# A change to a kernel

A Trainium2 kernel in Tile. Each change is traced through the code before it is run; then its result is given, and at the end why.

## The inputs

From the reference program:

~~~python
D_MODEL = 1024
BATCH = 1
SEQ = 2048
DEPTH = 2
DEC_BATCH = 8
DEC_SEQ = 1
PAST_LEN = 2048
PAGE_SIZE = 128
N_A_LAYERS = DEPTH // 2
N_B_LAYERS = DEPTH - N_A_LAYERS
E_A = D_MODEL
GROUP_CH = 16
N_GROUPS = E_A // GROUP_CH
P_STATE = 64
N_HEADS = 16
HEAD_DIM = D_MODEL // N_HEADS
E_B = N_HEADS * HEAD_DIM
Q_BLOCK = 128
SB_BIAS_INIT = -7.0
EPS = 1e-6
kernel_name = 'yoco_s5_stickbreak_decoder_step'
F32 = jnp.float32
~~~

The reference program's inputs, by name, type and shape:

~~~text
x_prompt: float32 [1, 2048, 1024]
x_sample: float32 [8, 1, 1024]
c_prompt: float32 [1, 1024]
c_sample: float32 [8, 1024]
state_ssm_re: float32 [1, 8, 64, 64]
state_ssm_im: float32 [1, 8, 64, 64]
cache_k: float32 [160, 128, 16, 64]
cache_v: float32 [160, 128, 16, 64]
page_table: int32 [8, 16]
g_pre_a: float32 [1, 1024]
g_post_a: float32 [1, 1024]
w_mod_a: float32 [1, 1024, 3072]
b_mod_a: float32 [1, 3072]
w_in_a: float32 [1, 1024, 2048]
lam_re: float32 [1, 64, 64]
lam_im: float32 [1, 64, 64]
log_dt: float32 [1, 64]
bmat_re: float32 [1, 64, 64, 16]
bmat_im: float32 [1, 64, 64, 16]
cmat_re: float32 [1, 64, 16, 64]
cmat_im: float32 [1, 64, 16, 64]
d_skip: float32 [1, 1024]
w_glu: float32 [1, 1024, 1024]
b_glu: float32 [1, 1024]
w_out_a: float32 [1, 1024, 1024]
g_kv: float32 [1024]
w_mod_kv: float32 [1024, 2048]
b_mod_kv: float32 [2048]
w_kv: float32 [1024, 2048]
g_pre_b: float32 [1, 1024]
g_post_b: float32 [1, 1024]
w_mod_b: float32 [1, 1024, 3072]
b_mod_b: float32 [1, 3072]
w_in_b: float32 [1, 1024, 2048]
sb_bias: float32 [1, 16]
w_out_b: float32 [1, 1024, 1024]
~~~

## The kernel

This version passes the check below. Parts that the changes do not touch are left out, as marked.

~~~python
from contextlib import ExitStack
import numpy as np
import concourse.bass as bass
import concourse.tile as tile
from concourse import mybir
FT = mybir.dt.float32
FR = mybir.dt.float32r
BF = mybir.dt.bfloat16
I32 = mybir.dt.int32
AF = mybir.ActivationFunctionType
OP = mybir.AluOpType
PSUM = bass.MemoryType.PSUM
DRAM = bass.MemoryType.DRAM
D = 1024
SEQ = 2048
NS = 8
NG = 64
GC = 16
PS = 64
NH = 16
HD = 64
PG = 128
NPG = 16
KT = 8
NGP = NG // 2
# ... lines 26 to 31 left out
class Kern:
    def __init__(self, tc, ins, outs, scr):
        self.tc, self.nc, self.I, self.O, self.scr = tc, tc.nc, ins, outs, scr
    def mm(self, out, lhsT, rhs, start, stop):
        self.nc.tensor.matmul(out, lhsT, rhs, start=start, stop=stop, skip_group_check=True)
    def tr(self, out, in_):
        n = in_.shape[0]
        b = in_.start_partition()
        self.nc.tensor.transpose(out, in_, self.idf[b:b + n, b:b + n])
    def rsqrt(self, pool, ss, n, m, tag):
# ... lines 42 to 47 left out
        for _ in range(3):
            nc.vector.scalar_tensor_tensor(t, y, -0.5, y, OP.mult, OP.mult)
            nc.vector.tensor_tensor(t, t, v, OP.mult)
            nc.vector.scalar_tensor_tensor(y, t, 1.5, y, OP.add, OP.mult)
        return y
    def pool(self, ctx, name, bufs=1, side="left"):
        return ctx.enter_context(self.tc.tile_pool(name=name, bufs=bufs, side=side, reuse_waits="tile"))
    def run(self, stop=99):
        with ExitStack() as ctx:
            self.ctx = ctx
            tc = self.tc
            self.cp = ctx.enter_context(tc.tile_pool(name="cp", bufs=1))
            with tc.tile_pool(name="ps", bufs=2, space=PSUM) as self.ps:
                self.nC = 2
                self.consts()
                self.rp = ctx.enter_context(tc.tile_pool(name="rp", bufs=3))
# ... lines 64 to 68 left out
                    self.phase_a2()
                    if stop <= 2:
                        return
                    self.phase_b1()
            if stop <= 3:
                return
# ... lines 75 to 80 stand in the diff
                if stop <= 4:
                    return
                self.phase_b3()
    def consts(self):
        nc, cp = self.nc, self.cp
# ... lines 86 to 89 left out
        sel = cp.tile([128, 32], FT, name="sel")
        sel2 = cp.tile([128, 32], FT, name="sel2")
        nc.vector.tensor_add(sel, self.idf[:, 0:32], self.idf[:, 32:64])
        nc.vector.tensor_add(sel2, self.idf[:, 64:96], self.idf[:, 96:128])
        nc.vector.tensor_add(sel, sel, sel2)
        self.sel = sel
        self.sel4 = cp.tile([128, 4], FT, name="sel4")
        nc.vector.tensor_reduce(self.sel4, self.idf.rearrange("p (a b) -> p a b", a=4), axis=mybir.AxisListType.X, op=OP.add)
# ... lines 98 to 103 left out
        self.zero = cp.tile([128, 1], FT, name="zero")
        nc.vector.memset(self.zero, 0.0)
        self.one = cp.tile([128, 1], FT, name="one")
        nc.vector.memset(self.one, 1.0)
    def psA(self):
        return self.ps.tile([128, 512], FT, tag="A", name="psA")
    def psB(self):
        return self.ps.tile([128, 2, 512], FT, tag="B", name="psB")
    def psC(self):
        return self.ps.tile([128, 512], FT, tag="C", name="psC", bufs=self.nC)
    def psZ(self):
        return self.ps.tile([128, 512], FT, tag="Z", name="psZ", bufs=3)
# ... lines 116 to 129 left out
    def silu_c(self, pool):
# ... lines 131 to 134 left out
        sg = pool.tile([72, 128], FT, name="csig")
        nc.scalar.activation(sg, c, AF.Tanh, scale=0.5)
# ... lines 137 to 143 left out
    def mod_wide(self, pool, w, c0, width, kparts):
# ... lines 145 to 148 left out
        for q in range(kparts):
            wt = pool.tile([128, step, width], FT, tag="mw", name="mw", bufs=4)
            nc.sync.dma_start(wt, dram(w, q * step * 128 * ncols + c0, [[ncols, 128], [128 * ncols, step], [1, width]]))
            for s in range(step):
                k = q * step + s
                g = k % 4
                self.mm(p[32 * g:32 * g + 32, :], self.cT[:, k, :], wt[:, s, :], k < 4, k >= 4)
        m = pool.tile([128, width], FT, tag="msb", name="msb")
        nc.scalar.activation(m, p, AF.Copy)
        nf = width // 128
        p = self.psC()
        for f in range(nf):
            self.mm(p[:, f * 9:(f + 1) * 9], m[:, f * 128:(f + 1) * 128], self.sel[:, 0:9], True, True)
        return p[:, :9 * nf].rearrange("p (f n) -> p f n", n=9)
    def mod_finish(self, p, dst, f0, nf, b_mod, g, one):
        nc = self.nc
        d = dst[:, f0:f0 + nf, :]
        sh = [128, nf, 9]
        nc.vector.tensor_add(d, p, self.vT[:, b_mod + f0:b_mod + f0 + nf, None].to_broadcast(sh))
        if g is not None:
            gg = self.vT[:, g + f0:g + f0 + nf, None].to_broadcast(sh)
            nc.vector.scalar_tensor_tensor(d, d, one, gg, OP.add, OP.mult)
    def mod_tiles(self, kind, n):
        return [self.cp.tile([128, KT, 9], FT, name=f"mod_{kind}{i}") for i in range(n)]
    def mods_later(self, pool, todo):
        nc = self.nc
        jobs = [(j, f) for j in todo for f in range(KT)]
        def load(j, f):
            w, c0 = j[0], j[1]
            ncols = w.shape[-1]
            ts = []
            for q in range(2):
                t = pool.tile([128, 4, 128], FT, tag="mw", name="mw", bufs=3)
# ... lines 182 to 188 stand in the diff
                nxt = load(*jobs[i + 1])
            p = self.psC()[:, :128]
# ... lines 191 to 210 stand in the diff
        n = [0]
        def t(shape=(128, NGP), dt=FT):
            n[0] += 1
            return pool.tile(list(shape), dt, name=f"s5t{n[0]}", tag=f"s5t{n[0]}")
        lam = t((96, 128))
# ... lines 216 to 219 left out
        V.tensor_copy(lam[64:96].rearrange("p (a b) -> p a b", a=2), ldt[:, :, None].to_broadcast([32, 2, 64]))
        p = self.psB()[:, 0]
        self.tr(p[:, :96], lam)
# ... lines 223 to 226 left out
        def rnd(x, scale):
            k = t()
            V.tensor_scalar(k, x, scale, MAGIC, OP.mult, OP.add)
            V.tensor_scalar(k, k, MAGIC, None, OP.subtract)
            return k
        def expf(x):
# ... lines 233 to 235 left out
            V.scalar_tensor_tensor(r, k, -0.693359375, xc, OP.mult, OP.add)
            V.scalar_tensor_tensor(r, k, 2.12194440e-4, r, OP.mult, OP.add)
# ... lines 238 to 264 left out
        f4, q4, f2, odd, sg, d1, d2 = t(), t(), t(), t(), t(), t(), t()
# ... lines 266 to 277 left out
        W = t((128, 2, NGP))
# ... lines 279 to 310 left out
        def raw(src):
            st = pool.tile([32, 2048], FT, tag="s5raw", name="s5raw", bufs=2)
            nc.scalar.dma_start(st, dram(src, 0, [[2048, 32], [1, 2048]]))
            return st
        for ri, nm in enumerate(("cmat_re", "cmat_im")):
            st = pool.tile([32, 16, 2, 64], FT, tag="s5raw", name="s5raw", bufs=2)
# ... lines 317 to 323 left out
        for ri, nm in enumerate(("bmat_re", "bmat_im")):
            st = raw(I[nm]).rearrange("q (m c) -> q c m", c=16)
# ... lines 326 to 384 left out
        self.h0S = self.s5c.tile([128, NS, NG], FT, name="h0S")
        p = self.psB()[:, 0]
        for a in range(4):
            st = pool.tile([128, 128], FT, tag="s5h", name="s5h", bufs=2)
# ... lines 389 to 396 left out
        for g2 in range(2):
# ... lines 398 to 404 left out
    def s5_prep(self, gp):
        nc, sp = self.nc, self.sp
        V, G = nc.vector, nc.gpsimd
# ... lines 408 to 412 left out
        B = P[:, 18:50].rearrange("p (r c) -> p r c", r=2)
# ... lines 414 to 418 left out
        V.tensor_mul(u1, B[:, :, None, :].to_broadcast(sh), apr[:, None, 0:8, None].to_broadcast(sh))
        V.tensor_mul(u2, B[:, ::-1][:, :, None, :].to_broadcast(sh), api[:, None, 0:8, None].to_broadcast(sh))
        G.tensor_sub(EP[:, 0], u1[:, 0], u2[:, 0])
        G.tensor_add(EP[:, 1], u1[:, 1], u2[:, 1])
# ... lines 423 to 425 left out
        V.tensor_mul(x1, w[:, :, None, :].to_broadcast(sh), vr[:, None, :, None].to_broadcast(sh))
        V.tensor_mul(x2, w[:, ::-1][:, :, None, :].to_broadcast(sh), vi[:, None, :, None].to_broadcast(sh))
        G.tensor_sub(tab[:, 0], x1[:, 0], x2[:, 0])
        G.tensor_add(tab[:, 1], x1[:, 1], x2[:, 1])
# ... lines 430 to 432 left out
        V.tensor_mul(t1, C[:, :, None, :].to_broadcast(sh), apr[:, None, :, None].to_broadcast(sh))
        V.tensor_mul(t2, C[:, ::-1][:, :, None, :].to_broadcast(sh), api[:, None, :, None].to_broadcast(sh))
        for g2 in range(2):
            s = slice(g2 * 64, g2 * 64 + 64)
            G.tensor_add(F9[0:64, g2], t1[s, 0], t2[s, 0])
            G.tensor_sub(F9[64:128, g2], t1[s, 1], t2[s, 1])
        return gp, P, EP, tab, F9
    def s5_first(self, gp, P, EP, tab, F9):
        nc, sp = self.nc, self.sp
# ... lines 442 to 448 stand in the diff
        nc.sync.dma_start(U[0:16, :, 264:272], us)
        wE = tile_([128, 2, 128], "wE", 2)
        p = self.psC()
        for ri in range(2):
            self.tr(p[:, ri * 128:(ri + 1) * 128], EP[:, ri].rearrange("p j c -> p (j c)"))
        nc.scalar.activation(wE, p[:, :256].rearrange("p (r m) -> p r m", r=2), AF.Copy)
        p = self.psC()
        for g2 in range(2):
            self.mm(p[g2 * 32:g2 * 32 + 32, :128], P[:, 148 + g2 * 16:180 + g2 * 16], F9[:, g2, 0:8, :], True, True)
        kt = tile_([64, 128], "kt")
        nc.scalar.activation(kt, p[:64, :128], AF.Copy)
        V.scalar_tensor_tensor(kt[:, 0:16], self.dmask, self.dcol[:, gp:gp + 1], p[:64, 0:16], OP.mult, OP.add)
        T = tile_([128, 2, 128], "T", 2)
        for g2 in range(2):
            g = 2 * gp + g2
            nc.sync.dma_start(dram(self.kpad, g * 3840 + 112, [[240, 16], [1, 128]]), kt[g2 * 32:g2 * 32 + 16])
        for g2 in range(2):
            g = 2 * gp + g2
            nc.sync.dma_start(T[:, g2], dram(self.kpad, g * 3840, [[16, 8], [240, 16], [1, 128]]))
        tabf = tab.rearrange("p r a b -> p r (a b)")
        e = self.psB()
        for ri in range(2):
            for g2 in range(2):
                self.mm(e[g2 * 64:g2 * 64 + 64, ri, :272], wE[:, ri, g2 * 64:g2 * 64 + 64], U[:, g2], True, True)
        nc.scalar.activation(self.esamp[:, :, gp, :], e[:, :, 264:272], AF.Copy)
        c_ = tabf[:, 0:1].to_broadcast([128, 2, 256])
        s_ = tabf[:, 1:2].to_broadcast([128, 2, 256])
# ... lines 476 to 478 left out
        G.tensor_add(d[:, 0], A[:, 0], Bt[:, 0])
        G.tensor_sub(d[:, 1], A[:, 1], Bt[:, 1])
        sg = tile_([128, 2, 256], "A", 2)
        r8 = P[:, 146:147].to_broadcast([128, 256])
        for ri in range(2):
            V.tensor_tensor_scan(sg[:, ri], r8, d[:, ri], 0.0, OP.mult, OP.add)
        A2, B2 = tile_([128, 2, 256], "B", 2), tile_([128, 2, 256], "d")
# ... lines 486 to 497 stand in the diff
        return gp, T, U, F9, S
    def s5_second(self, gp, T, U, F9, S):
        nc, sp = self.nc, self.sp
        yg = sp.tile([128, 2, 272], FT, tag="yg", name="yg", bufs=2)
        for g2 in range(2):
            g = 2 * gp + g2
            y = self.psC()[:, :272]
            self.mm(y, T[:, g2], U[:, g2], True, False)
            self.mm(y, F9[:, g2, 1:9, :], S[:, g2], False, True)
            nc.scalar.activation(yg[:, g2], y, AF.Gelu_apprx_tanh)
            nc.sync.dma_start(dram(self.ygT, g * 16 * NC1, [[256, 8], [NC1, 16], [1, 256]]), yg[:, g2, 0:256])
        nc.sync.dma_start(dram(self.ygT, gp * 32 * NC1 + SEQ, [[NC1, 16], [16 * NC1, 2], [1, 8]]),
                          yg[0:16, :, 256:264])
    def s5_states(self, pool):
        nc, O = self.nc, self.O
        p = self.psC()
        self.tr(p[:64, :128], self.fin.rearrange("p r q -> p (r q)"))
# ... lines 515 to 519 left out
        for ri, nm in enumerate(("state_ssm_re", "state_ssm_im")):
            st = pool.tile([128, 2, 128], FT, tag="sst", name="s5h")
            nc.sync.dma_start(st, dram(self.I[nm], 0, [[128, 128], [16384, 2], [1, 128]]))
            p = self.psC()
# ... lines 524 to 530 left out
        for ri, nm in enumerate(("s_ssm_re", "s_ssm_im")):
# ... lines 532 to 538 left out
            st = pool.tile([128, 2, 128], FT, tag="sst", name="sst")
            nc.scalar.activation(st, p[:, :256].rearrange("p (a b) -> p a b", a=2), AF.Copy)
            nc.sync.dma_start(dram(O[nm], 0, [[128, 128], [16384, 2], [1, 128]]), st)
    def split_w(self, pool, w, ncols, c0, width):
        nc = self.nc
        hi = pool.tile([128, KT, width], FR, tag="wh", name="wh", bufs=2)
        lo = pool.tile([128, KT, width], FR, tag="wl", name="wl", bufs=2)
        for q in range(2):
            raw = self.rp.tile([128, 4, width], FT, tag="wraw", name="wraw")
# ... lines 548 to 559 left out
    def x_block(self, xp, cb):
        nc, I = self.nc, self.I
        xt = []
# ... lines 563 to 574 left out
    def h_block(self, xp, cb, xt, sc, sh):
        nc = self.nc
        hi, lo = self.h[cb]
# ... lines 578 to 588 left out
    def phase_a1(self):
# ... lines 590 to 596 left out
        with ExitStack() as c1:
# ... lines 598 to 604 left out
            W = lambda slot: self.split_w(wp, I["w_in_a"], 2 * D, slot * 128, 128)
            with ExitStack() as c2:
                early = self.pool(c2, "early")
                xp = self.pool(c2, "xp", side="right")
                sc, sh = self.mod_tiles("a", 2)
                with ExitStack() as c3:
# ... lines 611 to 614 left out
                    for f in range(2):
                        self.mod_finish(self.mod_wide(mp, I["w_mod_a"], f * 512, 512, 4), sh, f * 4, 4, b, None, 0)
                        self.mod_finish(self.mod_wide(mp, I["w_mod_a"], D + f * 512, 512, 4), sc, f * 4, 4, b + 8, g, 1.0)
                        if f == 0:
                            xt = self.x_block(xp, 0)
                            w = [W(0), W(1)]
                self.h_block(xp, 0, xt, sc, sh)
                with ExitStack() as c3:
                    xq = self.pool(c3, "xq", side="right")
                    xt = self.x_block(xq, 1)
# ... lines 625 to 629 left out
            with ExitStack() as c2:
                xp = self.pool(c2, "xp2", side="right")
# ... lines 632 to 646 left out
        for c0, n in (((0, 512),) if cb < 3 else ((0, 256), (256, 264))):
# ... lines 648 to 663 left out
    def linears(self, wp, ep, w):
        I = self.I
        W = lambda slot: self.split_w(wp, I["w_in_a"], 2 * D, slot * 128, 128)
# ... lines 667 to 670 left out
        units = self.s5_units()
        gp = 0
# ... lines 673 to 680 left out
        for _ in units:
            pass
    def s5_units(self):
        a = self.s5_prep(0)
        prev = None
        for gp in range(NGP):
            nxt = self.s5_prep(gp + 1) if gp + 1 < NGP else None
# ... lines 688 to 693 left out
    def linears_tail(self, wp, ep):
        I = self.I
# ... lines 696 to 700 left out
    def sample_cols(self, pool, xs, sc, sh, hhi, hlo, cols, extra=None):
# ... lines 702 to 710 left out
        for s_, b_, hi, lo in ([(sc, sh, hhi, hlo)] + ([extra] if extra else [])):
# ... lines 712 to 716 left out
    def stage_w(self, slot, w, ncols, c0):
# ... lines 718 to 722 left out
        self.W[slot] = his, los
        def load():
            for k in range(KT):
                for a in range(2):
                    raw = self.rp.tile([128, 512], FT, tag="wraw", name="wraw")
                    nc.sync.dma_start(raw, dram(w, k * 128 * ncols + c0 + a * 512, [[ncols, 128], [1, 512]]))
                    s = slice(a * 512, a * 512 + 512)
                    nc.scalar.activation(his[k][:, s], raw, AF.Copy)
                    (nc.gpsimd if k % 2 else nc.vector).tensor_sub(los[k][:, s], raw, his[k][:, s].bitcast(FT))
                    yield
        return load()
    def load_w(self, *a):
        for _ in self.stage_w(*a):
            pass
    def fm_r(self, out, whi, wlo, c, hhi, hlo):
        n = 3 * KT
        i = 0
        for k in range(KT):
            for a, b in ((whi, hhi), (whi, hlo), (wlo, hhi)):
                self.mm(out, a[k][:, c], b[:, k], i == 0, i == n - 1)
                i += 1
    def tm_r(self, out, M, hhi, hlo, cols, whi, wlo):
        n = 3 * KT
        i = 0
        for k in range(KT):
            for a, b in ((hhi, whi), (hhi, wlo), (hlo, whi)):
                for h in range(2):
                    self.mm(out[h][:M], a[:, k, cols], b[k][:, h * 512:h * 512 + 512], i == 0, i == n - 1)
                i += 1
    def out_proj(self, xpool, M, yhi, ylo, cols, whi, wlo, x_src, G, dst):
        nc = self.nc
        if self.nC == 2:
# ... lines 755 to 761 stand in the diff
        ss = xpool.tile([128, 2], FT, tag="ss", name="ss")[:M]
        for h in range(2):
            jk = xpool.tile([128, 512], BF, tag="jk", name="jk")[:M]
            nc.scalar.activation(jk, p[h][:M], AF.Square, accum_out=ss[:, h:h + 1])
        nc.vector.tensor_add(ss[:, 0:1], ss[:, 0:1], ss[:, 1:2])
        rs = self.rsqrt(xpool, ss[:, 0:1], M, 1, "rs")
        for h in range(2):
            c = slice(h * 512, h * 512 + 512)
            xo = xpool.tile([128, 512], FT, tag="xo", name="xo")[:M]
            nc.vector.scalar_tensor_tensor(xo, p[h][:M], rs, G[:M, c], OP.mult, OP.mult)
            (nc.vector if h else nc.gpsimd).tensor_add(x[:, c], x[:, c], xo)
        nc.sync.dma_start(dst, x)
    def phase_a2(self):
        nc, tc, I = self.nc, self.tc, self.I
        self.W = {}
        with ExitStack() as c2:
            xp = self.pool(c2, "a2x", side="right")
            yp = self.pool(c2, "a2y", side="right")
            gp = self.pool(c2, "a2g", side="right")
            rp = self.pool(c2, "a2r", side="right")
# ... lines 782 to 785 left out
            mods = self.mods_later(rp, [
                (wa, 2 * D, ga, o["b_mod_a"] + 16, o["g_post_a"], 0.0, self.gD[0]),
                (wb, 0, self.mb[1], o["b_mod_b"], None, 0.0, None),
                (wb, D, self.mb[0], o["b_mod_b"] + 8, o["g_pre_b"], 1.0, None),
                (wk, 0, self.mkv[1], o["b_mod_kv"], None, 0.0, None),
                (wk, D, self.mkv[0], o["b_mod_kv"] + 8, o["g_kv"], 1.0, None),
                (wb, 2 * D, gb, o["b_mod_b"] + 16, o["g_post_b"], 0.0, self.gD[1])])
            for i, _ in enumerate(self.stage_w("w0", I["w_glu"], D, 0)):
                if i % 2:
                    next(mods)
            Ga = xp.tile([128, D], FT, name="Ga")
            nc.sync.dma_start(Ga, dram(self.gD, 0, [[0, 128], [1, D]]))
            bg = self.vo["b_glu"]
            def gate_in(H, jj):
                n = 264 if (H, jj) == (0, 0) else 256
                hi = gp.tile([128, KT, 264], FR, tag="ghi", name="ghi")
                lo = gp.tile([128, KT, 264], FR, tag="glo", name="glo")
                ts = []
                for k in range(KT):
                    t = gp.tile([128, 264], FT, tag="yg", name="yg", bufs=8)
                    self.load_cols(t, self.ygT, k, H, jj)
                    nc.scalar.activation(hi[:, k, :n], t[:, :n], AF.Copy)
                    nc.vector.tensor_sub(lo[:, k, :n], t[:, :n], hi[:, k, :n].bitcast(FT))
                    ts.append(t)
                return hi, lo, ts
            todo = [(H, jj) for H in range(2) for jj in range(4)]
            g = gate_in(0, 0)
            self.load_w("w1", I["w_out_a"], D, 0)
            for c, (H, jj) in enumerate(todo):
                n = 264 if c == 0 else 256
                yhi = yp.tile([128, KT, 264], FR, tag="yhi", name="yhi")
                ylo = yp.tile([128, KT, 264], FR, tag="ylo", name="ylo")
                hi, lo, ts = g
                for f in range(KT):
                    z = yp.tile([128, 264], FT, tag="z", name="z", bufs=2)
                    self.load_cols(z, self.zT, f, H, jj)
                    p = self.psA()[:, :n]
                    self.fm_r(p, *self.W["w0"], slice(f * 128, f * 128 + 128), hi[:, :, :n], lo[:, :, :n])
                    sg = yp.tile([128, 264], FT, tag="sg", name="sg")[:, :n]
                    nc.scalar.activation(sg, p, AF.Sigmoid, bias=self.vT[:, bg + f:bg + f + 1])
# ... lines 826 to 835 left out
                for q in range(2):
                    off = (H * 1024 + 2 * jj + q) * D
                    rows = [[8 * D, 128], [1, D]]
                    self.out_proj(xp, 128, yhi, ylo, slice(q * 128, q * 128 + 128), *self.W["w1"],
                                  dram(I["x_prompt"], off, rows), Ga, dram(self.x1, off, rows))
                if c == 0:
                    gs = xp.tile([128, D], FT, tag="x", name="gsr", bufs=2)[:8]
                    nc.sync.dma_start(gs, self.gD[0, 1:9])
                    self.out_proj(xp, 8, yhi, ylo, slice(256, 264), *self.W["w1"],
                                  I["x_sample"].rearrange("a b d -> (a b) d"), gs, self.x1[SEQ:NC1])
            assert next(mods, None) is None
# ... lines 847 to 852 left out
    def norm_rows(self, xp, t):
        nc = self.nc
        xt = []
        ss = xp.tile([128, 2], FT, tag="ss", name="ss")
        for i in range(2):
            x = xp.tile([128, D], FT, tag="x", name="x", bufs=2)
            nc.sync.dma_start(x, self.x1[t * 256 + i * 128:t * 256 + i * 128 + 128])
            nc.scalar.activation(self.psB(), x.rearrange("p (h n) -> p h n", h=2), AF.Square, accum_out=ss[:, i:i + 1])
            xt.append(x)
        rs = self.rsqrt(xp, ss, 128, 2, "rs")
        for i in range(2):
            nc.vector.tensor_scalar(xt[i], xt[i], rs[:, i:i + 1], None, OP.mult)
        return xt
# ... lines 866 to 872 stand in the diff
                for i in range(2):
                    self.tr(p[:, i * 128:i * 128 + 128], xt[i][:, k * 128:(k + 1) * 128])
                h = xp.tile([128, 256], FT, tag="h", name="h", bufs=2)
                nc.scalar.activation(h, p[:, :256], AF.Identity, scale=sc[:, k, 0:1], bias=sh[:, k, 0:1])
# ... lines 877 to 887 stand in the diff
        self.kT = self.scr("kT", [2, D, SEQ])
        self.qT = self.scr("qT", [2, D, SEQ])
# ... lines 890 to 928 stand in the diff
                for i in range(2):
                    self.tr(p[:, i * 128:i * 128 + 128], kf[:, i * 128:i * 128 + 128])
                pk = op.tile([128, 2, 128], FT, tag="pk", name="pk")
                nc.scalar.activation(pk, p[:, :256].rearrange("p (i f) -> p i f", i=2), AF.Copy)
                nc.sync.dma_start(dram(O["p_k"], t * 256 * D + f * 128, [[D, 128], [128 * D, 2], [1, 128]]), pk)
            late = []
            def k_block(f, t, n, h):
                p = fm_block(f, n, h, self.W["w0"])
                kf = op.tile([128, 264], FT, tag="kf", name="kf")
                nc.scalar.activation(kf[:, :n], p, AF.Copy)
                o = op.tile([128, 2, 256], FR, tag="kq", name="kq")
# ... lines 940 to 946 stand in the diff
                late.append((f, t, kf))
            def v_block(i, t, h):
                M = 128 if i < 2 else 8
                p = self.psB()
                self.tm_r([p[:, 0], p[:, 1]], M, *h, slice(i * 128, i * 128 + M), *self.W["w1"])
                for a in range(2):
# ... lines 953 to 955 left out
                    else:
                        nc.scalar.activation(v, p[:M, a], AF.Copy)
                    dst = dram(O["p_v"], (t * 256 + i * 128) * D + a * 512, [[D, 128], [1, 512]]) if i < 2 else \
                        dram(O["s_v"], a * 512, [[D, 8], [1, 512]])
                    nc.sync.dma_start(dst, v)
            def sample_rows(dst):
                for half in range(2):
                    ps = self.psC()
                    for fi in range(4):
                        self.tr(ps[:8, fi * 128:fi * 128 + 128], scol[:, half * 4 + fi])
# ... lines 966 to 1011 stand in the diff
            for _ in units:
                pass
    def sample_setup(self):
        nc, I, cp = self.nc, self.I, self.cp
        self.pt = cp.tile([1, NS * NPG], I32, name="pt")
        nc.sync.dma_start(self.pt, dram(I["page_table"], 0, [[NS * NPG, 1], [1, NS * NPG]]))
        self.page_dmas = []
        self.npages = I["cache_k"].shape[0]
        self.sbias = cp.tile([128, NH], FT, name="sbias")
        nc.sync.dma_start(self.sbias, dram(I["sb_bias"], 0, [[0, 128], [1, NH]]))
        self.scolb = cp.tile([128, 1], FT, name="scolb")
        nc.sync.dma_start(self.scolb, dram(I["sb_bias"], 0, [[0, 8], [1, 16], [1, 1]]))
        self.wsD = self.scr("wsD", [NS, 128, NPG * NH])
    def page(self, dst, cache, s, pg, c0, width):
        nc = self.nc
        ld, (r,) = nc.values_load_multi_w_load_instructions(
            self.pt[:, s * NPG + pg:s * NPG + pg + 1], engines=[mybir.EngineType.SP], min_val=0, max_val=self.npages - 1)
        if len(self.page_dmas) >= 8:
            info = mybir.DependencyInfo(mybir.DependencyClass.NoSync, mybir.DependencyReason.SCHED_ONLY)
            for i in ld:
                self.tc.add_manual_dep(i.ins, self.page_dmas[-8], info, reason="registers")
        d = nc.sync.dma_start(dst, cache[bass.ds(r, 1)].rearrange("a p h d -> (a p) (h d)")[:, c0:c0 + width])
# ... lines 1034 to 1039 stand in the diff
                qb = sp.tile([128, 512], FT, tag="qb", name="qb")
                nc.sync.dma_start(qb, dram(self.qs, s * D + a * 512, [[0, 128], [1, 512]]))
                for pg in range(NPG):
                    kp = sp.tile([128, 512], FT, tag="kp", name="kp", bufs=2)
                    self.page(kp, I["cache_k"], s, pg, a * 512, 512)
# ... lines 1045 to 1084 stand in the diff
            W = sp.tile([128, 4, NPG * NH + 16], FT, tag="W", name="W")
            nc.gpsimd.memset(W[:, :, NPG * NH:], 0.0)
            nc.sync.dma_start(W[:, :, :NPG * NH], dram(self.wsD, r * 4 * 128 * 256, [[256, 128], [128 * 256, 4], [1, 256]]))
            for half in range(2):
                zb = sp.tile([128, 4, 4], FT, tag="zbs", name="zbs")
                nc.sync.dma_start(zb, dram(self.zbT, half * 512 * NC1 + SEQ + r * 4, [[NC1, 128], [128 * NC1, 4], [1, 4]]))
                p = self.psA()
                for pg in range(NPG):
                    for s in range(4):
                        vp = sp.tile([128, 512], FT, tag="vp", name="vp", bufs=4)
                        self.page(vp, I["cache_v"], r * 4 + s, pg, half * 512, 512)
                        self.mm(p[s * 32:s * 32 + 32], W[:, s, pg * 16:pg * 16 + 32], vp, pg == 0, pg == NPG - 1)
                        if s % 2:
                            yield
                m = self.rp.tile([128, 8, HD], FT, tag="wraw", name="m")
                nc.vector.tensor_mul(m, p.rearrange("p (h d) -> p h d", h=8),
                                     self.sel[:, half * 8:half * 8 + 8, None].to_broadcast([128, 8, HD]))
                mf = m.rearrange("p h d -> p (h d)")
                p = self.psC()
                for k in range(4):
                    self.mm(p[:, k * 4:k * 4 + 4], mf[:, k * 128:k * 128 + 128], self.sel4, True, True)
                ys = sp.tile([128, 2, 16], FR, tag="ys", name="ys")
# ... lines 1107 to 1113 left out
    def phase_b2(self, lp):
        nc, tc, I, O = self.nc, self.tc, self.I, self.O
        self.yT = self.scr("yT", [2, D, NC1])
        with ExitStack() as c:
            sp = self.pool(c, "b2s", side="right")
# ... lines 1119 to 1127 left out
                t = lp.tile([128, 8, 128], FT, tag="V", name="V", bufs=3)
# ... lines 1129 to 1138 left out
            def front(u):
                hp, m, half, h, par, n = u
# ... lines 1141 to 1144 left out
                bias = self.sbias[:, h:h + 1]
                if par is None:
                    for a in range(2):
                        q = slice(a * 128, a * 128 + 128)
                        L = n if a else n - 128
                        z = self.psZ()
                        zz = z[:, :n]
                        self.mm(zz, qq[:, q], x[:, :n], True, False)
                        self.mm(zz, ql[:, q], x[:64, :n], False, False)
                        self.mm(zz[:, L - 128:n], self.idb, self.msk[:, :n - L + 128], False, True)
                        nc.scalar.activation(s[:, a * 512:a * 512 + n], zz, AF.Sigmoid, scale=0.125, bias=bias)
# ... lines 1156 to 1159 left out
                    (nc.gpsimd if TP else nc.vector).tensor_scalar(v3(cc, 0), s3, -1.0, 1.0, OP.mult, OP.add)
                    rev = cc[:, 0:N][:, ::-1]
                    nc.vector.tensor_tensor_scan(rev, rev, self.bnd[m % 4][:, ::-1], 1.0, OP.mult, OP.add)
                    nc.vector.tensor_mul(s3, s3, v3(cc, 1))
                    for a in range(2):
                        carry[h, a] = cc[:, a * (n + 1):a * (n + 1) + 1]
# ... lines 1166 to 1173 stand in the diff
                    self.mm(z, ql[:, q], x[:64, b:b + w], False, not last)
                    if last:
                        self.mm(z[:, w - 128:w], self.idb, self.msk[:, :128], False, True)
                    nc.scalar.activation(s[:, b:b + w], z, AF.Sigmoid, scale=0.125, bias=bias)
                ENG_T(nc, self, cc, s, z, n, h)
# ... lines 1179 to 1186 left out
                nc.vector.tensor_tensor_scan(rev, rev, self.zero.to_broadcast([128, n]), init, OP.mult, OP.add)
# ... lines 1188 to 1190 left out
            def back(u, s):
                hp, m, half, h, par, n = u
                if not par:
                    wT[h] = ap.tile([128, 8, 256], FT, tag="wT", name="wT", bufs=4)
                for a in ((0, 1) if par is None else (par,)):
                    nn = n - 128 if par is None and a == 0 else n
                    so = 512 * a if par is None else 0
                    for b in range(0, nn // 128, 4):
                        nb = min(4, nn // 128 - b)
                        p = self.psC()
# ... lines 1201 to 1209 left out
            def vals(u, wt):
                hp, m, half, h, par, n = u
# ... lines 1212 to 1217 left out
                for kt in range(nk):
                    c0 = 128 if kt == nk - 1 and (half or m < 4) else 0
# ... lines 1220 to 1222 left out
                if half == 0:
# ... lines 1224 to 1229 left out
                    nc.sync.dma_start(dram(self.yT, hp * 128 * NC1 + m * 256, [[NC1, 128], [D * NC1, 2], [1, 256]]), y.bitcast(FT))
# ... lines 1231 to 1236 left out
            carry, wT, o_, late = {}, {}, [None], []
            us = []
            for hp in range(NH // 2):
                for m in range(8):
                    for half in ((1, 0) if m >= 4 else (0,)):
                        for h in (2 * hp, 2 * hp + 1):
                            for par in ((None,) if half == m // 4 and m % 4 < 2 else range(2)):
                                us.append((hp, m, half, h, par, min((2 * m + (par is None or par) + 1) * 128 - half * 1024, 1024)))
# ... lines 1245 to 1248 left out
            for i, u in enumerate(us):
                hp, m, half, h, par, n = u
                if i % NU == 0:
                    load_x(hp, 1)
                if i % NU == 28 and hp < 7:
                    load_x(hp + 1, 0)
                if not par and h % 2 == 0 and half == (1 if m >= 4 else 0) and (hp, m) != (7, 7):
                    load_q(*((hp, m + 1) if m < 7 else (hp + 1, 0)))
# ... lines 1257 to 1263 stand in the diff
            for x in pend:
                back(*x)
            late.pop()()
            for g in (samples, wload):
                for _ in g:
                    pass
    def phase_b3(self):
        nc, tc, I, O = self.nc, self.tc, self.I, self.O
        with ExitStack() as c:
            xp = self.pool(c, "b3x", side="right")
            yp = self.pool(c, "b3y", 2, side="right")
            Gb = xp.tile([128, D], FT, name="Gb")
            nc.sync.dma_start(Gb, dram(self.gD, 9 * D, [[0, 128], [1, D]]))
            ow = self.W["w0"]
            for t in range(8):
                n = 264 if t == 7 else 256
                y = [yp.tile([128, KT, 264], FR, tag=g, name=g) for g in ("yhi", "ylo")]
                for a in range(2):
                    nc.sync.dma_start(y[a].bitcast(FT)[:, :, :n], dram(self.yT, a * D * NC1 + t * 256, [[NC1, 128], [128 * NC1, KT], [1, n]]))
                for i in range(2):
                    off = (t * 256 + i * 128) * D
                    rows = [[D, 128], [1, D]]
                    self.out_proj(xp, 128, y[0], y[1], slice(i * 128, i * 128 + 128), ow[0], ow[1],
                                  dram(self.x1, off, rows), Gb, dram(O["y_prompt"], off, rows))
                if t == 7:
                    gs = xp.tile([128, D], FT, tag="x", name="gsr", bufs=2)
# ... lines 1290 to 1324 left out
~~~

## The check

Each version is built for the chip and then run in the instruction-level simulator with its race detector on. The run must end, and the outputs must be finite and agree with the reference within bounds. A version can fail by a data race, a semaphore race, a deadlock, NaN or inf, wrong values, a read of memory that it has not written, or a refusal by the build. The simulator fills memory that was never written with NaN and refuses most reads of bytes that still belong to an earlier tile. Tile gives a tile its slot at its first write; tiles of one tag take their slots in the order in which the code first writes them, while other ready work may be reordered; a deadlock over slots is found when the kernel is built.

## Change 1, to the kernel above

~~~diff
--- before.py
+++ after.py
@@ -75,6 +75,7 @@
             with ExitStack() as c:
                 self.ps = c.enter_context(tc.tile_pool(name="ps2", bufs=2, space=PSUM, reuse_waits="tile"))
                 self.nC = 3
+                self.turn = 0
                 lp = self.pool(c, "b2l")
                 self.wr = self.pool(c, "wr2")
                 self.phase_b2(lp)
@@ -182,7 +183,20 @@
                 nc.sync.dma_start(t, dram(w, q * 512 * ncols + c0 + f * 128, [[ncols, 128], [128 * ncols, 4], [1, 128]]))
                 ts.append(t)
             return ts
+        def finish(m, j, f):
+            p = self.psC()[:, :9]
+            self.mm(p, m, self.sel[:, 0:9], True, True)
+            w, c0, dst, b, g, one, gd = j
+            self.mod_finish(p[:, None, :], dst, f, 1, b, g, one)
+            if gd is not None and f % 4 == 3:
+                p = self.psC()
+                for q in range(4):
+                    self.tr(p[:9, q * 128:q * 128 + 128], dst[:, f - 3 + q])
+                r = self.rp.tile([128, 512], FT, tag="wraw", name="mrow")[:9]
+                nc.vector.tensor_copy(r, p[:9])
+                nc.sync.dma_start(gd[:, (f - 3) * 128:(f + 1) * 128], r)
         nxt = load(*jobs[0])
+        late = None
         for i, (j, f) in enumerate(jobs):
             cur = nxt
             if i + 1 < len(jobs):
@@ -191,20 +205,14 @@
             for k in range(KT):
                 g = k % 4
                 self.mm(p[32 * g:32 * g + 32, :], self.cT[:, k, :], cur[k // 4][:, g, :], k < 4, k >= 4)
-            m = pool.tile([128, 128], FT, tag="msb", name="msb")
+            m = pool.tile([128, 128], FT, tag="msb", name="msb", bufs=2)
             nc.scalar.activation(m, p, AF.Copy)
-            p = self.psC()[:, :9]
-            self.mm(p, m, self.sel[:, 0:9], True, True)
-            w, c0, dst, b, g, one, gd = j
-            self.mod_finish(p[:, None, :], dst, f, 1, b, g, one)
-            if gd is not None and f % 4 == 3:
-                p = self.psC()
-                for q in range(4):
-                    self.tr(p[:9, q * 128:q * 128 + 128], dst[:, f - 3 + q])
-                r = pool.tile([128, 512], FT, tag="mrow", name="mrow")[:9]
-                nc.vector.tensor_copy(r, p[:9])
-                nc.sync.dma_start(gd[:, (f - 3) * 128:(f + 1) * 128], r)
+            if late:
+                finish(*late)
+            late = (m, j, f)
             yield
+        finish(*late)
+        yield
     def s5_params(self, pool):
         nc, I, cp = self.nc, self.I, self.cp
         V = nc.vector
@@ -442,7 +450,7 @@
         V, G = nc.vector, nc.gpsimd
         tile_ = lambda shape, tag, bufs=1, dt=FT: sp.tile(shape, dt, tag=tag, name=tag, bufs=bufs)
         U = tile_([128, 2, 272], "U", 2)
-        G.memset(U[:, :, 256:272], 0.0)
+        V.memset(U[:, :, 256:272], 0.0)
         nc.sync.dma_start(U[:, :, 0:256], dram(self.uV, gp * 2 * 32768, [[256, 128], [32768, 2], [1, 256]]))
         us = dram(self.uS, gp * 2 * 128, [[8, 16], [128, 2], [1, 8]])
         nc.sync.dma_start(U[112:128, :, 256:264], us)
@@ -486,12 +494,12 @@
         V.tensor_mul(A2, sg, c_)
         V.tensor_mul(B2, sg[:, ::-1], s_)
         S = tile_([128, 2, 272], "S", 2)
-        G.memset(S[:, :, 0:1], 0.0)
-        G.memset(S[:, :, 264:272], 0.0)
+        V.memset(S[:, :, 0:1], 0.0)
+        V.memset(S[:, :, 264:272], 0.0)
+        nc.scalar.activation(S[:, :, 256:264], self.h0S[:, :, 2 * gp:2 * gp + 2].rearrange("p s g -> p g s"), AF.Copy)
         for g2 in range(2):
             s = slice(g2 * 64, g2 * 64 + 64)
-            G.tensor_copy(S[:, g2, 256:264], self.h0S[:, :, 2 * gp + g2])
-            G.tensor_sub(S[0:64, g2, 1:256], A2[s, 0, 0:255], B2[s, 0, 0:255])
+            (V if g2 else G).tensor_sub(S[0:64, g2, 1:256], A2[s, 0, 0:255], B2[s, 0, 0:255])
             G.tensor_add(S[64:128, g2, 1:256], A2[s, 1, 0:255], B2[s, 1, 0:255])
         V.tensor_sub(self.fin[:, 0, gp:gp + 1], A2[:, 0, 255:256], B2[:, 0, 255:256])
         V.tensor_add(self.fin[:, 1, gp:gp + 1], A2[:, 1, 255:256], B2[:, 1, 255:256])
@@ -755,7 +763,8 @@
             p = self.psB()
             p = [p[:, 0], p[:, 1]]
         else:
-            p = [self.psZ(), self.psZ()]
+            self.turn ^= 1
+            p = [self.psA(), self.psA()] if self.turn else [self.psZ(), self.psZ()]
         x = xpool.tile([128, D], FT, tag="x", name="xres", bufs=2)[:M]
         nc.sync.dma_start(x, x_src)
         self.tm_r(p, M, yhi, ylo, cols, whi, wlo)
@@ -866,7 +875,7 @@
     def norm_cols(self, xp, hp, t, xt, mods):
         nc = self.nc
         sc, sh = mods
-        hi, lo = (hp.tile([128, KT, 264], FR, tag=f"{g}{t % 2}", name=f"{g}{t % 2}") for g in ("hi", "lo"))
+        hi, lo = (hp[t % 2].tile([128, KT, 264], FR, tag=f"{g}{t % 2}", name=f"{g}{t % 2}") for g in ("hi", "lo"))
         def go():
             for k in range(KT):
                 p = self.psC()
@@ -877,11 +886,11 @@
                 nc.scalar.activation(hi[:, k, :256], h, AF.Copy)
                 (nc.gpsimd if k % 2 else nc.vector).tensor_sub(lo[:, k, :256], h, hi[:, k, :256].bitcast(FT))
                 yield
-            if t == 0:
+            if t == 1:
                 xs = xp.tile([128, D], FT, tag="x", name="xs", bufs=2)[:8]
                 nc.sync.dma_start(xs, self.x1[SEQ:NC1])
                 self.sample_cols(xp, xs, sc, sh, hi, lo, slice(256, 264))
-        n = 264 if t == 0 else 256
+        n = 264 if t == 1 else 256
         return go(), hi[:, :, :n], lo[:, :, :n]
     def phase_b1(self):
         nc, tc, I, O = self.nc, self.tc, self.I, self.O
@@ -890,39 +899,34 @@
         self.qs = self.scr("qs", [NS, D])
         self.zbT = self.scr("zbT", [D, NC1])
         with ExitStack() as c:
+            hp1 = self.pool(c, "b1h1", side="right")
             op = self.pool(c, "b1o", 2, side="right")
             sp = self.pool(c, "b1s", side="right")
-            hp = self.pool(c, "b1h", side="right")
             xp = self.pool(c, "b1x", side="right")
+            hp = (self.pool(c, "b1h0", side="right"), hp1)
             self.sample_setup()
             units = self.sample_keys(sp)
-            acc = [0.0]
-            def more(w):
-                acc[0] += w
-                while acc[0] >= 1:
-                    acc[0] -= 1
-                    next(units, None)
-            def fm_block(f, n, h, w):
-                p = self.psA()[:, :n]
+            def fm_block(f, n, h, w, deep=False):
+                p = (self.psB()[:, 0] if deep and f % 2 else self.psA())[:, :n]
                 self.fm_r(p, *w, slice(f * 128, f * 128 + 128), *h)
                 return p
             def parts_out(o, dst, f, t):
                 nc.sync.dma_start(dram(dst, f * 128 * SEQ + t * 256, [[SEQ, 128], [D * SEQ, 2], [1, 256]]), o.bitcast(FT))
             def q_block(f, t, n, h):
-                p = fm_block(f, n, h, self.W["w0"])
+                p = fm_block(f, n, h, self.W["w0"], True)
                 o = op.tile([128, 2, 256], FR, tag="kq", name="kq")
                 nc.scalar.activation(o[:, 0], p[:, :256], AF.Copy)
                 nc.vector.tensor_sub(o[:, 1], p[:, :256], o[:, 0].bitcast(FT))
                 parts_out(o, self.qT, f, t)
-                if t == 0:
+                if t == 1:
                     nc.vector.tensor_copy(scol[:, f], p[:, 256:264])
             def z_block(f, t, n, h):
-                p = fm_block(f, n, h, self.W["w1"])
+                p = fm_block(f, n, h, self.W["w1"], True)
                 z = op.tile([128, 264], FT, tag="kf", name="z")[:, :n]
                 nc.scalar.activation(z, p, AF.Sigmoid)
                 nc.vector.tensor_mul(z, z, p)
                 nc.sync.dma_start(self.zbT[f * 128:f * 128 + 128, t * 256:t * 256 + 256], z[:, :256])
-                if t == 0:
+                if t == 1:
                     nc.sync.dma_start(self.zbT[f * 128:f * 128 + 128, SEQ:NC1], z[:, 256:264])
             def k_rows(f, t, kf):
                 p = self.psC()
@@ -940,7 +944,7 @@
                 nc.vector.tensor_copy(o[:, 0], kf[:, :256])
                 nc.vector.tensor_sub(o[:, 1], kf[:, :256], o[:, 0].bitcast(FT))
                 parts_out(o, self.kT, f, t)
-                if t == 0:
+                if t == 1:
                     nc.vector.tensor_copy(scol[:, f], kf[:, 256:264])
                 if late:
                     k_rows(*late.pop())
@@ -966,46 +970,56 @@
                     qo = op.tile([128, 512], FT, tag="v", name="qo")
                     nc.scalar.activation(qo[:8], ps[:8], AF.Copy)
                     nc.sync.dma_start(dram(dst, half * 512, [[D, 8], [1, 512]]), qo[:8])
-            scol = hp.tile([128, KT, 8], FT, name="scol")
+            scol = hp1.tile([128, KT, 8], FT, name="scol")
             steps = [(ps, t) for ps in range(2) for t in range(8)]
             mods = (self.mb, self.mkv)
             cols, *h = self.norm_cols(xp, hp, 0, self.norm_rows(xp, 0), mods[0])
             for _ in cols:
                 pass
             self.load_w("w1", I["w_in_b"], 2 * D, D)
+            total = 8 * 2 * NPG + 6
+            done = [0, 0]
+            def more():
+                done[0] += 1
+                while done[1] < total * done[0] // (13 * 16):
+                    done[1] += 1
+                    next(units, None)
             for s, (ps, t) in enumerate(steps):
-                n = 264 if t == 0 else 256
-                share = 0.0 if s == 0 else 136 / (15 * 16 - 12)
+                n = 264 if t == 1 else 256
                 nxt = steps[s + 1] if s + 1 < 16 else None
+                cols = iter(())
                 for f in range(KT):
+                    next(cols, None)
                     (k_block if ps else q_block)(f, t, n, h)
-                    more(share)
+                    if s > 1:
+                        more()
+                    if f == 0 and nxt:
+                        xt = self.norm_rows(xp, nxt[1])
                     if f == 3 and nxt:
-                        xt = self.norm_rows(xp, nxt[1])
+                        cols, *nh = self.norm_cols(xp, hp, nxt[1], xt, mods[nxt[0]])
                 if late:
                     k_rows(*late.pop())
-                if t == 0:
+                if t == 1:
                     sample_rows(O["s_k"] if ps else self.qs)
-                if nxt:
-                    cols, *nh = self.norm_cols(xp, hp, nxt[1], xt, mods[nxt[0]])
                 if (ps, t) == (0, 7):
                     self.load_w("w0", I["w_kv"], 2 * D, 0)
                 if ps == 0:
                     for f in range(KT):
-                        if nxt:
+                        next(cols, None)
+                        z_block(f, t, n, h)
+                        if s > 1:
+                            more()
+                else:
+                    for i in range(3 if t == 1 else 2):
+                        for _ in range(4):
+                            if s > 1:
+                                more()
+                        for _ in range(2):
                             next(cols, None)
-                        z_block(f, t, n, h)
-                        more(share)
-                else:
-                    for i in range(3 if t == 0 else 2):
-                        for _ in range(4):
-                            more(share)
-                            if nxt:
-                                next(cols, None)
                         v_block(i, t, h)
+                for _ in cols:
+                    pass
                 if nxt:
-                    for _ in cols:
-                        pass
                     h = nh
                 if (ps, t) == (0, 7):
                     self.load_w("w1", I["w_kv"], 2 * D, D)
@@ -1034,6 +1048,7 @@
         self.page_dmas.append(d.ins.name)
     def sample_keys(self, sp):
         nc, I = self.nc, self.I
+        chain = iter(())
         for s in range(NS):
             zs = sp.tile([128, NPG, NH], FT, tag="zs", name="zs", bufs=2)
             for a in range(2):
@@ -1045,40 +1060,50 @@
                     nc.vector.tensor_mul(kp, kp, qb)
                     nc.vector.tensor_reduce(zs[:, pg, a * 8:a * 8 + 8], kp.rearrange("p (h d) -> p h d", h=8),
                                             axis=mybir.AxisListType.X, op=OP.add)
-                    if pg % 2 and (a, pg) != (1, NPG - 1):
-                        yield
-            p = self.psC()
-            for a in range(2):
-                self.tr(p[:, a * 128:a * 128 + 128], zs[:, a * 8:a * 8 + 8].rearrange("p g h -> p (g h)"))
-            sg = sp.tile([128, 2, 128], FT, tag="sg", name="sg")
-            nc.scalar.activation(sg, p[:, :256].rearrange("p (a t) -> p a t", a=2), AF.Sigmoid, scale=0.125, bias=self.scolb)
-            c = sp.tile([128, 2, 129], FT, tag="c", name="c")
-            nc.vector.tensor_scalar(c[:, :, 0:128], sg, -1.0, 1.0, OP.mult, OP.add)
-            nc.vector.memset(c[:, :, 128:129], 1.0)
-            for a in range(2):
-                nc.vector.tensor_tensor_scan(c[:, a, 0:128][:, ::-1], c[:, a, 0:128][:, ::-1],
-                                             self.zero.to_broadcast([128, 128]), 1.0, OP.mult, OP.add)
-            p = self.psC()
-            for a in range(2):
-                self.tr(p[:1, a * 128:a * 128 + 128], c[:, a, 0:1])
-            E = sp.tile([1, 24, NH], FT, tag="E", name="E")
-            nc.vector.memset(E, 1.0)
-            nc.vector.tensor_copy(E[:, 0:15].rearrange("p g h -> p (g h)"), p[:1, 16:256])
-            for st in (1, 2, 4, 8):
-                nc.vector.tensor_mul(E[:, 0:16], E[:, 0:16], E[:, st:16 + st])
-            p = self.psC()
-            for a in range(2):
-                self.mm(p[:, a:a + 1], E[:, a * 8:a * 8 + 8].rearrange("p g h -> p (g h)"), self.one[:1], True, True)
-            Ec = sp.tile([128, 2], FT, tag="Ec", name="Ec")
-            nc.vector.tensor_copy(Ec, p[:, :2])
-            p = self.psC()
-            for a in range(2):
-                nc.vector.scalar_tensor_tensor(sg[:, a], c[:, a, 1:129], Ec[:, a:a + 1], sg[:, a], OP.mult, OP.mult)
-                self.tr(p[:, a * 128:a * 128 + 128], sg[:, a])
-            ws = sp.tile([128, NPG, NH], FT, tag="zs", name="ws", bufs=2)
-            nc.scalar.activation(ws.rearrange("p g h -> p (g h)"), p[:, :256], AF.Copy)
-            nc.sync.dma_start(self.wsD[s], ws.rearrange("p g h -> p (g h)"))
+                    if pg % 3 == 2:
+                        next(chain, None)
+                    yield
+            chain = self.sample_weights(sp, s, zs)
+        for _ in chain:
             yield
+    def sample_weights(self, sp, s, zs):
+        nc = self.nc
+        p = self.psC()
+        for a in range(2):
+            self.tr(p[:, a * 128:a * 128 + 128], zs[:, a * 8:a * 8 + 8].rearrange("p g h -> p (g h)"))
+        sg = sp.tile([128, 2, 128], FT, tag="sg", name="sg")
+        nc.scalar.activation(sg, p[:, :256].rearrange("p (a t) -> p a t", a=2), AF.Sigmoid, scale=0.125, bias=self.scolb)
+        c = sp.tile([128, 2, 129], FT, tag="c", name="c")
+        nc.vector.tensor_scalar(c[:, :, 0:128], sg, -1.0, 1.0, OP.mult, OP.add)
+        nc.vector.memset(c[:, :, 128:129], 1.0)
+        for a in range(2):
+            nc.vector.tensor_tensor_scan(c[:, a, 0:128][:, ::-1], c[:, a, 0:128][:, ::-1],
+                                         self.zero.to_broadcast([128, 128]), 1.0, OP.mult, OP.add)
+        yield
+        p = self.psC()
+        for a in range(2):
+            self.tr(p[:1, a * 128:a * 128 + 128], c[:, a, 0:1])
+        E = sp.tile([1, 24, NH], FT, tag="E", name="E")
+        nc.vector.memset(E, 1.0)
+        nc.vector.tensor_copy(E[:, 0:15].rearrange("p g h -> p (g h)"), p[:1, 16:256])
+        for st in (1, 2, 4, 8):
+            nc.vector.tensor_mul(E[:, 0:16], E[:, 0:16], E[:, st:16 + st])
+        yield
+        p = self.psC()
+        for a in range(2):
+            self.mm(p[:, a:a + 1], E[:, a * 8:a * 8 + 8].rearrange("p g h -> p (g h)"), self.one[:1], True, True)
+        Ec = sp.tile([128, 2], FT, tag="Ec", name="Ec")
+        nc.vector.tensor_copy(Ec, p[:, :2])
+        for a in range(2):
+            nc.vector.scalar_tensor_tensor(sg[:, a], c[:, a, 1:129], Ec[:, a:a + 1], sg[:, a], OP.mult, OP.mult)
+        yield
+        p = self.psC()
+        for a in range(2):
+            self.tr(p[:, a * 128:a * 128 + 128], sg[:, a])
+        ws = sp.tile([128, NPG, NH], FT, tag="zs", name="ws", bufs=2)
+        nc.scalar.activation(ws.rearrange("p g h -> p (g h)"), p[:, :256], AF.Copy)
+        nc.sync.dma_start(self.wsD[s], ws.rearrange("p g h -> p (g h)"))
+        yield
     def sample_vals(self, sp):
         nc, I = self.nc, self.I
         for r in range(2):
@@ -1166,8 +1191,7 @@
                     return s
                 diag = half * 1024 + n == (2 * m + par + 1) * 128
                 q = slice(par * 128, par * 128 + 128)
-                for b in range(0, n, 512):
-                    w = min(512, n - b)
+                for b, w in {640: ((0, 384), (384, 256))}.get(n, [(b, min(512, n - b)) for b in range(0, n, 512)]):
                     last = diag and b + w == n
                     z = self.psZ()[:, :w]
                     self.mm(z, qq[:, q], x[:, b:b + w], True, False)
@@ -1257,7 +1281,7 @@
                 pend.append((u, front(u)))
                 if len(pend) > LAG:
                     back(*pend.pop(0))
-                if i % 11 in (0, 3, 6, 9):
+                if (i + 1) * 13 // 30 > i * 13 // 30:
                     next(samples, None)
                 if i % 16 == 5:
                     next(wload, None)
~~~

### Trace

1. Hunks in diff order.
   - `run`: adds `self.turn = 0` beside the `ps2` pool.
   - `mods_later`: a nested `finish`; job i's selector matmul, `mod_finish` and `gd` store move to after job i+1's matmuls; `msb` gets 2 buffers, `mrow` moves to `rp` under tag `wraw`; one extra `yield` at the end.
   - `s5_first`: U and S memsets move from GpSimd to Vector, the h0S copy to Scalar, one `tensor_sub` to Vector.
   - `out_proj`: alternates `psA` and `psZ` when `nC` is 3.
   - `norm_cols`/`phase_b1`: sample columns move from t 0 to t 1; pools `b1h0`/`b1h1`; q and z blocks use `psB` on odd f; new schedule for `units` and `cols`.
   - `sample_keys`: tail split into the generator `sample_weights`.
   - `phase_b2`: score split for n = 640, and a new rate for `samples`.

2. `finish` moves the `gD` store. In the old loop job i did its matmuls, `mod_finish`, and for `f % 4 == 3` the store to `gd`, all before `yield`. In the new loop job i ends with `late = (m, j, f)` and `yield`; `finish` for job i runs inside the next `next(mods)`. The consumer must thus be one trip further to see the same write.

3. Running the consumer by hand. `stage_w` yields once per (k, a): 8 × 2 = 16 times, i = 0..15. `if i % 2: next(mods)` fires for i = 1, 3, ..., 15, that is 8 calls. The first list entry is `(wa, 2 * D, ga, ..., self.gD[0])` and jobs 0..7 are its f = 0..7.
   - Call 1: job 0, `late` empty, no finish.
   - Call 5: job 4 matmuls, then `finish` of f = 3, which stores `gd[:, 0:512]`.
   - Call 8: job 7 matmuls, then `finish` of f = 6 (6 % 4 = 2, no store); `late` holds f = 7.
   The store of `gd[:, 512:1024]` belongs to f = 7 and runs only in call 9.

4. Does something call `next(mods)` a ninth time before gD is read? The lines after the loop are printed without a gap: `Ga = xp.tile([128, D], FT, name="Ga")` and `nc.sync.dma_start(Ga, dram(self.gD, 0, [[0, 128], [1, D]]))`. The loop's own body holds only the `if`. The four lines left out in `phase_a2` stand before `mods` exists. So the DMA asks for all 1024 elements of row 0 while the code has written only 0..511. Tile derives dependencies from program order, so the later store becomes a write after this read, not something it waits for. Columns 512..1023 come from DRAM scratch with no earlier writer under gD.
   The old code completed f = 7 in call 8, exactly in time. The slip of one is thus met on every schedule.

5. Where does this go? `Ga` is passed to every 128-row `out_proj` of `phase_a2` as `G[:M, c]`, multiplying `p[h]` into x and then `self.x1`, so half of x1 and everything after would be poisoned if the run went on. The first offence is the DMA into `Ga` itself.

6. Other `mods` places. `msb` with 2 buffers: m of job i is written before `finish` reads m of job i-1, two live, enough. `mrow` [128, 512] FT is the same size as the other printed `wraw` tiles and is released after its store. The count is now 49 yields against `assert next(mods, None) is None`; the calls that drain it are among lines left out, so this is not decidable.

7. `s5_first`. Can Scalar take the rearranged h0S view? Both sides are [128, 2, 8] in SBUF with partitions in dim 0, and the write covers S columns 256..263, disjoint from the memsets at 0 and 264..271. For g2 = 1 the Vector subtract reads A2 and B2 both at partition 64, so its two inputs start in one quadrant, which is the case the Trainium skill's Vector page asks for. Columns 1..255 plus 0, 256..263 and 264..271 still cover S. This closes.

8. PSUM. In the first pool A 2, B 2×2, C 2 banks make 8; `deep` takes one bank of an existing B tile and adds no tag. In `ps2`, A 2, C 3, Z 3 fit in the 8 banks the Trainium skill's PSUM page counts. For n = 640 the pieces (0, 384) and (384, 256) cover 640 and each stays under 512; the mask lands at w - 128 of the last.

9. `phase_b1`. t = 1 uses hi1/lo1 from `hp1`; `sample_cols` fills 256..263 at the end of `go`, which is drained before `h = nh`. `scol` is filled at t == 1 for all f before `sample_rows`. The next block's columns start at f = 3 and write the other parity's tiles. x tags: two `norm_rows` tiles, then `xs` after their last transposes; the next `norm_rows` comes a step later. No cycle appears.

10. `sample_keys`. Page yields: 8 × 2 × 16 = 256, plus 4 for the last chain, 260; `total` is 262. `more` runs 6 × 16 + 64 + 17 × 4 = 228 times against 208, and the rest is drained. Each chain but the last advances at pg 2, 5, 8, 11 of the next sample's a = 0, so its four parts end before the `zs` after that sample's. Slots: zs0 in 0, zs1 in 1, ws0 takes 0 after zs0's transposes, zs2 takes 0 after ws0's store. This closes.

11. Weighing. The gD read in step 4 depends on no timing and no hidden line: eight calls finish seven jobs, and the second half of row 0 has no writer yet. The forecast is a read of never-written DRAM scratch, which the simulator's NaN fill would expose. The nearest alternative is the same fault reported as NaN in `Ga` or x1. Nothing met earlier in the run failed.

Verdict before the run: it reads memory that it has not written, or goes out of bounds (chance of passing: 4 in 100).

### Result

The version produced NaN or inf.

~~~text
NonfiniteError: gD_90 has 65536 nan elements, 50%
~~~

## Trying a fix

Steps 3 and 4 found it: `Ga` reads 128 × 1024 elements of `gD_90`, and the 65536 NaN, 50%, are columns 512 to 1023, whose store waits for call 9. That call must precede the read; it also matches the one added `yield`, so the later `self.gD[1]` stores keep pace.

~~~diff
--- before.py
+++ after.py
@@ -803,4 +803,5 @@
                 if i % 2:
                     next(mods)
+            next(mods)
             Ga = xp.tile([128, D], FT, name="Ga")
             nc.sync.dma_start(Ga, dram(self.gD, 0, [[0, 128], [1, D]]))
~~~

The ninth call traces job 8's matmuls and then `finish` for f = 7, so both halves of row 0 are stored before `Ga` reads them. Later calls then finish the same jobs as in the passing version, and the 49th is available by the assert at the latest. The remaining risk lies in phases the failed run may not have reached, chiefly the 640 split, whose last `z` goes to the left-out `ENG_T`. Chance of passing: 84 in 100.

The patched version passed the check.

The pass confirms that one more call before the `Ga` read closes the fault; the patched version was not run on a chip. The patch cures it and gives up nothing of the change: the one-job lag stays. The forecast's "by the assert at the latest" likely holds, but rests on left-out draining calls. The pass covers the 640 split only together with the other hunks, so no hunk is proven alone.

## Why change 1 failed

The deciding rule is Tile's: it tracks dependencies through the accesses issued so far, so a read can wait only for a write issued earlier in program order. In the passing kernel call 8 itself stored f = 7, ahead of the `Ga` line.

A chip would be harmed too: the read precedes its write, so half the gate row is whatever DRAM held (not run).

The trace in hindsight. The verdict named a read of unwritten memory, and the check reported NaN or inf, which step 11 had only as the nearest alternative. Steps 3 and 4 decided it, with all deciding lines printed.

Step 9 is false in "The next block's columns start at f = 3": the generator is made at f = 3, after that trip's `next(cols, None)`, and first advanced at f = 4. Step 10 is false in "the rest is drained": with `total` 262 the 260 yields are used up by call 207 of 228, so none is left.

Step 4 is false in "The four lines left out in `phase_a2`" if read as a full count: lines 826 to 835 are left out there too. They stand after the read of `gD`, so its finding holds. Step 8 is false in "an existing B tile": each `self.psB()[:, 0]` makes a new tile under tag B, which holds a two-bank slot and uses one bank. The sum of 8 banks holds.

The failed run did not settle the later hunks; the patched version's pass covers them together in the simulator. Step 6 left the draining calls open, on left-out lines; the pass agrees with enough of them but does not count them. Whether the assert holds was decidable, though: a bare `yield` hands back None, as does the default of `next(mods, None)`, so the assert holds whether or not `mods` is used up, and only makes one more call.

To carry over. When a generator's work is delayed by one trip, recount each consumer's `next` calls up to the first read of what it stores, and check that the last store needed falls within them.
